# A change to a kernel

A Trainium2 kernel in raw Bass. Each change is traced through the code before it is run; then its result is given, and at the end why.

## The inputs

From the reference program:

~~~python
D_MODEL = 1024
BATCH = 1
SEQ = 1024
DEPTH = 1
GRID_W = 64
CTX_LEN = 256
D_MIX = D_MODEL
D_MLSTM = D_MIX // 2
D_CONV = D_MIX - D_MLSTM
M_HEADS = 4
V_DIM = D_MLSTM // M_HEADS
QK_DIM = V_DIM // 2
D_QK = M_HEADS * QK_DIM
N_GATES = 4 * M_HEADS
CHUNK = 128
CONV_WIDTH = 31
N_EXPERTS = 64
TOP_K = 8
D_EXPERT = D_MODEL // 4
D_SHARED = D_EXPERT
ROUTE_SCALE = 2.5
EXPERT_BLOCK = 128
EPS = 1e-6
IN_SPLITS = (D_QK, 2 * D_QK, 2 * D_QK + D_MLSTM, 2 * D_QK + 2 * D_MLSTM,
             2 * D_QK + 2 * D_MLSTM + N_GATES, 2 * D_QK + 2 * D_MLSTM + N_GATES + D_CONV)
D_IN = 2 * D_QK + 2 * D_MLSTM + N_GATES + 2 * D_CONV
CHUNK_2 = 64
LEFT_CHUNKS = 8
BAND = LEFT_CHUNKS + 1
ATTN_HEADS = 8
HEAD_DIM = 64
D_ATTN = ATTN_HEADS * HEAD_DIM
MAX_REL = 256
REL_FUTURE = CHUNK_2 - 1
N_REL = REL_FUTURE + MAX_REL + 1
D_SSM = D_MODEL // 2
SSM_GROUP = 16
SSM_GROUPS = D_SSM // SSM_GROUP
SSM_STATE = 64
STEP_MIN = 0.001
STEP_MAX = 0.1
N_BRANCH = 2
N_GROUPS = 4
TOP_K_2 = 2
def setup_inputs(seed=0):
    out = dict(first_inputs(seed))
    for name, value in second_inputs(seed + 1).items():
        if name != "x":
            out[name + "_2"] = value
    return out
def setup_inputs(seed=0):
    import zlib
    import numpy as np
    out = dict(_drawn_inputs(seed))
    spreads = {}
    factors = {'conv_ln_b': 2.819,
     'mix_norm_gain_2': 3.657,
     'b_gate_2': 8.0,
     'q_gain_2': 8.0,
     'k_gain_2': 5.985,
     'rel_bias_2': 5.44,
     'ssm_lambda_re_2': 64.0,
     'ssm_log_step_2': 18.887,
     'ssm_b_re_2': 31.728,
     'ssm_b_im_2': 24.624,
     'ssm_c_re_2': 28.848,
     'ssm_c_im_2': 24.952,
     'b_glu_2': 23.275,
     'group_bias_2': 46.705,
     'expert_bias_2': 33.413,
     'ssm_lambda_im_2': 6.289,
     'ffn_norm_gain_2': 4.721}
    for name, (base, spread) in spreads.items():
        noise = np.random.default_rng([zlib.crc32(name.encode()), seed]).standard_normal(out[name].shape)
        drawn = base * np.exp(spread * noise) if base else spread * noise
        out[name] = jnp.asarray(drawn.astype(out[name].dtype))
    for name, factor in factors.items():
        out[name] = (out[name] * factor).astype(out[name].dtype)
    return out
~~~

## The kernel

This version passes the check below. Parts that the changes do not touch are left out, as marked.

~~~python
import math
from contextlib import ExitStack
import concourse.bass as bass
from concourse import mybir
F32 = mybir.dt.float32
F32R = mybir.dt.float32r
I32 = mybir.dt.int32
ACT = mybir.ActivationFunctionType
ALU = mybir.AluOpType
AX_X = mybir.AxisListType.X
P = 128
D = 1024
KD = D // P
T = 1024
# ... lines 15 to 37 left out
        self.sem, self.n = nc.alloc_semaphore(name), 0
    def then(self, ins):
        self.n += 1
        return ins.then_inc(self.sem, 1)
    def wait(self, eng):
        eng.wait_ge(self.sem, self.n)
    def link(self, eng, ins):
        self.then(ins)
        self.wait(eng)
# ... lines 47 to 50 left out
    s.nc, s.A, s.out = nc, A, out
    sb = lambda name, shape, dt=F32: nc.alloc_sbuf_tensor(name, shape, dt)
    s.psum = nc.alloc_psum_tensor("psum", [P, 8 * 512], F32)
    s.bank = [s.psum[:, i * 512:(i + 1) * 512] for i in range(8)]
    s.ident = sb("ident", [P, P])
# ... lines 56 to 73 left out
    s.dve_c = Chain(nc, "dve_own")
    s.pool_c = Chain(nc, "pool_own")
# ... lines 76 to 81 left out
def sem(s, name):
    s.sems.append(s.nc.alloc_semaphore(name))
    return s.sems[-1]
# ... lines 85 to 91 left out
    nc, A = s.nc, s.A
# ... lines 93 to 168 left out
            def _(act):
                act.wait_ge(vecs_ready, 1)
                act.activation(cond[:, :, :].rearrange("p k j -> p j k"),
                               s.vec2[:, 0:16].rearrange("p (j k) -> p j k", j=2), ACT.Silu).then_inc(cond_ready, 1)
# ... lines 173 to 203 left out
        self.s, self.at, self.slots, self.part, self.gain_row = s, at, slots, part, gain_row
# ... lines 205 to 208 left out
        A, s = self.s.A, self.s
# ... lines 210 to 232 left out
        to = self.part[:, j % 2, :]
# ... lines 234 to 250 left out
        section, half = 2 + j // 2, j % 2
# ... lines 252 to 273 left out
        normed, turned, moved_a, moved_v = (sem(s, f"{name}_{x}") for x in ("normed", "turned", "moved_a", "moved_v"))
# ... lines 275 to 334 left out
def stage_norm_rows(s, name, dst, gain, shift, rows_to, keep):
    nc = s.nc
    G = 4
    with nc.sbuf_tensor(f"{name}_xn", [P, NT, D], F32) as xn, nc.sbuf_tensor(f"{name}_gain", [P, D], F32) as gain_row, \
            nc.sbuf_tensor(f"{name}_shift", [P, D], F32) as shift_row, \
            nc.sbuf_tensor(f"{name}_ss", [P, NT], F32) as ss, nc.sbuf_tensor(f"{name}_rs", [P, NT], F32) as rs:
        inverted, rooted, spread = sem(s, f"{name}_inverted"), sem(s, f"{name}_rooted"), sem(s, f"{name}_spread")
        scaled, normed_v, normed_p = (sem(s, f"{name}_{x}") for x in ("scaled", "normed_v", "normed_p"))
        turned, moved_a, moved_v, kept, src_kept, shift_set = (sem(s, f"{name}_{x}") for x in ("turned", "moved_a", "moved_v", "kept", "src_kept", "shift_set"))
# ... lines 344 to 353 left out
            def _(sp):
                for t in range(NT):
                    sp.dma_start(keep[t * P:(t + 1) * P, :], s.x[:, t, :]).then_inc(src_kept, 16)
                for t in range(NT):
                    wait_normed(sp, t)
                    sp.dma_start(rows_to[t * P:(t + 1) * P, :], xn[:, t, :]).then_inc(kept, 16)
                sp.wait_ge(kept, 16 * NT)
                sp.wait_ge(src_kept, 16 * NT)
# ... lines 362 to 373 left out
            def _(pool):
                if shift:
                    pool.wait_ge(shift_set, 1)
                for t in range(NT):
                    if by_pool(t):
                        pool.wait_ge(scaled, t + 1)
                        pool.tensor_tensor(xn[:, t, :], xn[:, t, :], shift_row[:, :], ALU.add).then_inc(normed_p, 1)
# ... lines 381 to 427 left out
    for j, before in reversed(list(enumerate((8, 10, 12, 14, 16, 18, 42, 45)))):
        plan.insert(before, ("ada", j, 0))
    return plan
def stage_project(s):
    nc, A = s.nc, s.A
# ... lines 433 to 436 left out
    for kind, _, _ in plan:
# ... lines 438 to 441 left out
    with nc.sbuf_tensor("w_ring", [P, 2, KD, 512], F32) as ring:
# ... lines 443 to 449 left out
        with nc.Block() as block, nc.sbuf_tensor("b_gt", [P, 2, N_GT], F32) as b_gt, \
                nc.sbuf_tensor("w_gt", [P, KD, N_GT], F32) as w_gt, \
                nc.sbuf_tensor("ada_slot", [P, KD // 2, 512], F32) as slot, nc.sbuf_tensor("ada_part", [P, 2, 512], F32) as part, \
# ... lines 453 to 578 left out
            def _(pool):
                c = s.pool_c
                c.then(pool.memset(s.v_aug[:, :, :, DV:DV + 1], 1.0))
                pool.memset(s.upad[:, :, :, :], 0.0).then_inc(pads_set, 1)
                later.load(pool)
# ... lines 584 to 589 left out
    V = {n: nc.sbuf_tensor(f"g_{n}", [P, STEPS, 2, H1], F32) for n in ("LI", "FG", "AB", "MN", "BT", "TOT", "CM", "MT", "tmp", "tmp2")}
    with ExitStack() as ctx:
        V = {n: ctx.enter_context(v) for n, v in V.items()}
# ... lines 593 to 596 left out
        flat = lambda t: t[:, :, :, :].rearrange("p j d h -> p (j d h)")
# ... lines 598 to 636 left out
                c.link(dve, dve.tensor_scalar(flat(V["tmp"]), flat(V["MT"]), -1.0, None, ALU.mult))
                c.then(dve.tensor_tensor(flat(s.EI), M, flat(V["MT"]), ALU.subtract))
                c.then(dve.tensor_tensor(flat(s.EN), flat(V["tmp"]), flat(V["BT"]), ALU.subtract))
# ... lines 640 to 670 left out
            def _(pool):
                pool.wait_ge(e_ready, 1)
                pool.partition_all_reduce(flat(s.EM), flat(s.E), P, bass.bass_isa.ReduceOp.max).then_inc(e_max, 1)
def mixer_inputs(s):
    nc, A = s.nc, s.A
# ... lines 676 to 682 left out
            def _(sp):
                for t in range(NC):
                    sp.dma_start(ctx_tok[:, t, :], A["ctx"][0, t * P:(t + 1) * P, :]).then_inc(ctx_in, 16)
# ... lines 686 to 866 left out
    nc, A = s.nc, s.A
# ... lines 868 to 872 left out
        h_ready, turned, moved_v, moved_a = (sem(s, f"x_{x}") for x in ("h_ready", "turned", "moved_v", "moved_a"))
        mean_done, centred, squared, var_done, y_inv, y_root, y_ready = (sem(s, f"x_{x}") for x in ("mean_done", "centred", "squared", "var_done", "y_inv", "y_root", "y_ready"))
        with nc.Block() as block:
            @block.sync
            def _(sp):
                sp.dma_start(norm_g[:, :], A["mlstm_norm_g"].rearrange("a h v -> a (h v)").to_broadcast([P, D_V])).then_inc(ng_in, 16)
            @block.gpsimd
            def _(pool):
                pool.tensor_tensor(sqh[:, :, :], s.h, s.h, ALU.mult).then_inc(sq_ready, 1)
                pool.wait_ge(ng_in, 16)
                for t in range(NT):
                    pool.tensor_tensor(s.sig_o[:, t, :], s.sig_o[:, t, :], norm_g[:, :], ALU.mult).then_inc(gate_ready, 1)
# ... lines 885 to 959 left out
class Post:
    def __init__(self, s, name, y, post, stack, loaded=None, x_back=None):
# ... lines 962 to 964 left out
        self.ss = stack.enter_context(s.nc.sbuf_tensor(f"{name}_pss", [P, NT], F32))
# ... lines 966 to 969 left out
        one = self.ss[:, t:t + 1]
# ... lines 971 to 978 left out
    def add(self, eng, t):
        if self.loaded and t < 2:
            eng.wait_ge(*self.loaded)
        if self.x_back:
            eng.wait_ge(self.x_back[t], 16)
        eng.wait_ge(self.scaled, t + 1)
        x = self.s.x[:, t, :]
        eng.tensor_tensor(x, x, self.y[:, t % self.slots, :], ALU.add).then_inc(self.added[t % 2], 1)
    def vector(self, dve, t):
        one = self.ss[:, t:t + 1]
# ... lines 989 to 1017 left out
        R = lambda ap: ap.bitcast(F32R)
# ... lines 1019 to 1070 left out
            def _(pool):
                for k in range(1, KD, 2):
                    src_part(pool, k)
                if inline:
                    inline.gpsimd(pool)
# ... lines 1076 to 1120 left out
        for part, src in zip((self.GATE, self.UP), self.sources):
# ... lines 1122 to 1128 left out
def stage_route1(s, mo, gate, mask, shared):
    nc, A = s.nc, s.A
    E = mo.E
    with nc.sbuf_tensor("w_router", [P, KD, E], F32) as w, nc.sbuf_tensor("b_router", [P, E], F32) as b, \
            nc.sbuf_tensor("score", [P, NT, E], F32) as score, nc.sbuf_tensor("biased", [P, NT, E], F32) as biased, \
            nc.sbuf_tensor("rest", [P, NT, E], F32) as rest, nc.sbuf_tensor("top", [P, NT, 8], F32) as top, \
# ... lines 1135 to 1138 left out
            def _(sp):
                sp.dma_start(w[:, :, :], A["w_router"][0].rearrange("(p k) e -> p k e", p=P)).then_inc(w_in, 16)
                sp.dma_start(b[:, :], A["b_router"][0:1, :].to_broadcast([P, E])).then_inc(w_in, 16)
                shared.load(sp)
            @block.tensor
            def _(pe):
                pe.wait_ge(w_in, 32)
                for t in range(NT):
                    for k in range(KD):
                        last = pe.matmul(s.bank[0][:, t * E:(t + 1) * E], s.hT[:, k, t * P:(t + 1) * P], w[:, k, :],
                                         start=(k == 0), stop=(k == KD - 1))
                last.then_inc(logits_done, 1)
            @block.scalar
            def _(act):
                act.wait_ge(logits_done, 1)
                act.activation(score[:, :, :], s.bank[0][:, :].rearrange("p (t e) -> p t e", e=E), ACT.Sigmoid).then_inc(scored, 1)
# ... lines 1155 to 1182 left out
        scattered, read_back, turned, iotas = (sem(s, f"{name}_{x}") for x in ("scattered", "read_back", "tab_turned", "iotas"))
# ... lines 1184 to 1219 left out
            def _(act):
                if side:
                    side.scalar(act)
# ... lines 1223 to 1267 left out
def stage_experts(s, mo, start, idx_g, idx_s, row_w):
    nc = s.nc
    E, F, NB, name = mo.E, mo.F, mo.NB, mo.name
    KF = F // P
    R = lambda ap: ap.bitcast(F32R)
    with ExitStack() as stack:
# ... lines 1274 to 1285 left out
        gathered, turned, xh_ready, xl_ready = (sem(s, f"{name}_{x}") for x in ("gathered", "turned", "xh_ready", "xl_ready"))
        gu_done, silu_ready, hid_ready, hid_turned = (sem(s, f"{name}_{x}") for x in ("gu_done", "silu_ready", "hid_ready", "hid_turned"))
        hh_ready, hl_ready, down_done, y_ready = (sem(s, f"{name}_{x}") for x in ("hh_ready", "hl_ready", "down_done", "y_ready"))
# ... lines 1289 to 1307 left out
        with nc.Block() as block:
# ... lines 1309 to 1362 left out
            def _(pe):
# ... lines 1364 to 1366 left out
                def turn():
                    for k in range(KD):
                        last = pe.transpose(bx[k // 4][:, (k % 4) * P:(k % 4 + 1) * P], xg[:, k * P:(k + 1) * P], s.ident[:, :])
                        if k % 4 == 3:
                            last.then_inc(turned, 1)
# ... lines 1372 to 1383 left out
                def one(g, b):
# ... lines 1385 to 1417 left out
            def _(act):
# ... lines 1419 to 1435 left out
                def one(g):
# ... lines 1437 to 1462 left out
            def _(dve):
# ... lines 1464 to 1476 left out
                def one(g):
# ... lines 1478 to 1497 left out
class Shared:
    KF, Y = F1 // P, 4
# ... lines 1500 to 1509 left out
        A = self.s.A
# ... lines 1511 to 1562 left out
    nc, A = s.nc, s.A
# ... lines 1564 to 1586 left out
            def _(sp):
                for t in range(NT):
                    sp.dma_start(acc[:, t, :], mo.acc[t * P:(t + 1) * P, :]).then_inc(acc_in[t], 16)
                    sp.dma_start(s.x[:, t, :], x_kept[t * P:(t + 1) * P, :]).then_inc(x_back[t], 16)
            @block.scalar
            def _(act):
                for t in range(NT):
                    act.wait_ge(acc_in[t], 16)
                    post.scalar(act, t)
                    if t >= 1:
                        post.sum_x(act, t - 1)
                post.sum_x(act, NT - 1)
            @block.gpsimd
            def _(pool):
                post.gpsimd(pool)
            @block.vector
            def _(dve):
                for t in range(NT):
                    post.vector(dve, t)
# ... lines 1606 to 1614 left out
GRP, SG, SP_ = 32, 16, 64
GG = GRP // 2
L2 = 8
NCH = T // L2
# ... lines 1619 to 1622 left out
class RelativeBias:
# ... lines 1624 to 1628 left out
        self.row = stack.enter_context(s.nc.sbuf_tensor("rext", [H2, REXT + 1], F32))
# ... lines 1630 to 1640 left out
    def extend(self, dve):
        row, lo, hi = self.row, self.LO, self.LO + N_REL
        dve.wait_ge(self.rel_in, 16)
        self.s.dve_c.link(dve, dve.tensor_scalar(row[:, lo:hi], row[:, lo:hi], -1.0, None, ALU.mult))
        dve.tensor_copy(row[:, 0:lo], row[:, lo:lo + 1].to_broadcast([H2, lo])).then_inc(self.ext_ready, 1)
        dve.tensor_copy(row[:, hi:REXT + 1], row[:, hi - 1:hi].to_broadcast([H2, REXT + 1 - hi])).then_inc(self.ext_ready, 1)
    def mask(self, dve):
        dve.wait_ge(self.loaded, 16 * H2)
        self.s.dve_c.then(dve.memset(self.tile[0:CHUNK2, :, 0:CHUNK2], -NEG))
        self.s.dve_c.then(dve.memset(self.tile[CHUNK2:P, :, KEYS - CHUNK2:KEYS], -NEG))
class SsmParameters:
    LRE, LIM, STEP, MAG, ANG, SH, CH, AR, AI, FR, FI, T0, T1, T2, M8, NR = range(16)
    def __init__(self, s, stack):
        self.s = s
        sb = lambda name, shape: stack.enter_context(s.nc.sbuf_tensor(name, shape, F32))
        self.lam, self.step2 = sb("lam", [GG, 3, P]), sb("step2", [GG, 2])
        self.par = sb("par", [P, 16, GG])
        self.PW = sb("pw", [P, 2, L2 + 1, GG])
        self.ES = sb("ssm_ES", [P, GG * NCH])[:, :].rearrange("p (g n) -> p g n", g=GG)
        flat = s.x[:, :, :].rearrange("p t n -> p (t n)")
        n_v = 2 * GG * (L2 + 1) * SG
# ... lines 1662 to 1668 stand in the diff
        self.X = quarter(3).rearrange("p (a n) -> p a n", a=4)
        self.scratch = by_state(quarter(3))
        self.CN = self.B[:, 0]
        levels = NCH.bit_length() - 1
        self.turn = quarter(0)[:, 256:256 + 2 * levels * GG].rearrange("p (r l g) -> p r l g", r=2, l=levels)
        self.ins, self.b_in, self.c_in = (sem(s, f"s_{x}") for x in ("ins", "b_in", "c_in"))
        self.spread, self.lam_turned, self.act_in, self.act_out, self.c_turned = (
            sem(s, f"s_{x}") for x in ("spread", "lam_turned", "act_in", "act_out", "c_turned"))
    def p(self, i):
        return self.par[:, i, :]
    def mul(self, dve, o, a, b):
        self.s.dve_c.link(dve, dve.tensor_tensor(o, a, b, ALU.mult))
    def add(self, dve, o, a, b):
        self.s.dve_c.link(dve, dve.tensor_tensor(o, a, b, ALU.add))
    def sub(self, dve, o, a, b):
        self.s.dve_c.link(dve, dve.tensor_tensor(o, a, b, ALU.subtract))
    def complex_mul(self, dve, re, im, ar, ai, br, bi, t0, t1):
# ... lines 1686 to 1691 left out
    def wide_complex_mul(self, eng, c, re, im, ar, ai, br, bi, t0, t1):
        c.then(eng.tensor_tensor(t0, ar, br, ALU.mult))
        c.link(eng, eng.tensor_tensor(t1, ai, bi, ALU.mult))
        c.link(eng, eng.tensor_tensor(re, t0, t1, ALU.subtract))
        c.then(eng.tensor_tensor(t0, ar, bi, ALU.mult))
        c.link(eng, eng.tensor_tensor(t1, ai, br, ALU.mult))
        c.link(eng, eng.tensor_tensor(im, t0, t1, ALU.add))
    def tables(self, pool, tmp):
        c = self.s.pool_c
        wide = lambda x, n: x.rearrange("p (g o) -> p g o", o=1).to_broadcast([P, x.shape[1], n])
        part = lambda i, g, n: tmp[:, i, 0:g * n].rearrange("p (g n) -> p g n", g=g)
        for d in range(L2 + 1):
            pr, pi = wide(self.PW[:, 0, d, :], SG), wide(self.PW[:, 1, d, :], SG)
            cr, ci = self.CT[:, 0], self.CT[:, 1]
            t0, t1 = part(0, GG, SG), part(1, GG, SG)
# ... lines 1707 to 1714 left out
        for l in range(NCH.bit_length() - 1):
            n = 1 << l
            for g in range(0, GG, GG // 2):
                gs = slice(g, g + GG // 2)
                self.wide_complex_mul(pool, c, self.EC[:, gs, n:2 * n], self.ES[:, gs, n:2 * n], self.EC[:, gs, 0:n], self.ES[:, gs, 0:n],
                                      wide(self.turn[:, 0, l, gs], n), wide(self.turn[:, 1, l, gs], n), part(0, GG // 2, n), part(1, GG // 2, n))
    def load(self, sp):
        A = self.s.A
        sp.dma_start(self.lam[:, 0, :], A["ssm_lambda_re_2"][0].rearrange("(g two) p -> g (two p)", two=2)).then_inc(self.ins, 16)
        sp.dma_start(self.lam[:, 1, :], A["ssm_lambda_im_2"][0].rearrange("(g two) p -> g (two p)", two=2)).then_inc(self.ins, 16)
        sp.dma_start(self.step2[:, :], A["ssm_log_step_2"][0].rearrange("(g two) -> g two", two=2)).then_inc(self.ins, 16)
# ... lines 1726 to 1774 left out
        for part in TWO_PI:
# ... lines 1776 to 1819 left out
    def inputs(self, dve):
        wide = lambda x, n: x.rearrange("p (g o) -> p g o", o=1).to_broadcast([P, GG, n])
# ... lines 1822 to 1824 left out
def stage_qkv(s, qT, kT, v_tok, q_tok, k_tok, bias, ssm):
    nc, A = s.nc, s.A
    w_src = A["w_in_2"][0].rearrange("(k p) n -> p k n", p=P)
    toks = (q_tok, k_tok, v_tok)
    with nc.sbuf_tensor("w2_ring", [P, 2, KD, 512], F32) as ring, nc.sbuf_tensor("qk_ss", [P, 2, NT * H2], F32) as ss:
        w_ready = [sem(s, f"a_w{i}") for i in range(3)]
        done, copied_v, copied_a, squared, inverted, rooted = (sem(s, f"a_{x}") for x in ("done", "copied_v", "copied_a", "squared", "inverted", "rooted"))
        normed, turned, moved_v, moved_a = (sem(s, f"a_{x}") for x in ("normed", "turned", "moved_v", "moved_a"))
        sq = (qT, kT)
        flat = lambda x: x[:, :, :].rearrange("p a b -> p (a b)")
# ... lines 1835 to 1869 left out
            def _(pool):
                for g in range(2):
                    pool.wait_ge(copied_v, NT // 2 * (g + 1))
                    pool.wait_ge(copied_a, NT // 2 * (g + 1))
                    pool.tensor_tensor(flat(sq[g]), flat(toks[g]), flat(toks[g]), ALU.mult).then_inc(squared, 1)
# ... lines 1875 to 1928 left out
class Attention:
# ... lines 1930 to 1934 left out
        self.least, self.sums = sb("least", [P, 2]), sb("sums_a", [P, 2, H2])
# ... lines 1936 to 1948 left out
    def score(self, pe, p):
# ... lines 1950 to 1953 left out
        for a in range(0, n, 512):
            w = min(512, n - a)
            for h in range(2):
                lanes = slice(h * HD, h * HD + HD)
# ... lines 1958 to 1961 left out
    def turn(self, pe, u):
        s, (n, _) = self.s, self.keys(u // 2)
# ... lines 1964 to 2015 left out
        n, _ = self.keys(u // 2)
# ... lines 2017 to 2024 left out
        n, _ = self.keys(u // 2)
# ... lines 2026 to 2058 left out
        n, _ = self.keys(u // 2)
# ... lines 2060 to 2069 left out
    def move_first(self, act, u):
        n, _ = self.keys(u // 2)
# ... lines 2072 to 2075 left out
        act.activation(self.prT[:, p % 2, u % 2, 0:w], self.s.bank[4][:, 0:w], ACT.Copy).then_inc(self.moved_a, 1)
    def move_inverse(self, act, i):
# ... lines 2078 to 2080 left out
        act.activation(self.invT[:, :, :], self.s.bank[5].rearrange("p (j q) -> p j q", j=H2 // 2), ACT.Copy).then_inc(self.inv_moved, 1)
# ... lines 2082 to 2093 left out
def stage_attention(s, qT, kT, v_tok, bias, yT, ssm):
    with ExitStack() as stack:
        at = Attention(s, stack, qT, kT, v_tok, bias, yT)
        tmp = stack.enter_context(s.nc.sbuf_tensor("ssm_tmp", [P, 2, GG // 2 * NCH // 2], F32))
        with s.nc.Block() as block:
            @block.gpsimd
            def _(pool):
                ssm.tables(pool, tmp)
            @block.tensor
            def _(pe):
                at.tensor(pe)
            @block.vector
            def _(dve):
                at.vector(dve)
            @block.scalar
            def _(act):
                at.scalar(act)
def attention2(s, yT, ssm):
    nc = s.nc
    s.gain_q_set = sem(s, "gain_q_set")
    with ExitStack() as ctx:
        sb = lambda name, shape: ctx.enter_context(nc.sbuf_tensor(name, shape, F32))
        s.gain_q = sb("gain_q", [P, 1])
        qT, kT, v_tok = sb("qT2", [P, 4, T]), sb("kT2", [P, 4, T]), sb("v2_tok", [P, NT, D_A])
        q_tok = s.x[:, 0:NT // 2, :].rearrange("p t (a n) -> p (t a) n", a=2)
        k_tok = s.x[:, NT // 2:NT, :].rearrange("p t (a n) -> p (t a) n", a=2)
        bias = RelativeBias(s, ctx)
        stage_qkv(s, qT, kT, v_tok, q_tok, k_tok, bias, ssm)
        stage_attention(s, qT, kT, v_tok, bias.tile, yT, ssm)
def bank_group(i):
    return 2 * (i % GG) + i // GG
def groups_of(i):
# ... lines 2126 to 2250 stand in the diff
                        for two in range(2):
# ... lines 2252 to 2276 stand in the diff
                for k in range(4):
                    last = pe.matmul(s.bank[i], wglu[:, k, m * P:(m + 1) * P], zT[:, k, n * 512:(n + 1) * 512], start=(k == 0), stop=(k == 3))
                last.then_inc(glu_done, 1)
# ... lines 2280 to 2326 stand in the diff
                cols = slice(n * 512, (n + 1) * 512)
# ... lines 2328 to 2336 stand in the diff
                b = VEC["b_glu_2"] + m
                act.activation(yT[:, m, n * 512:(n + 1) * 512], s.bank[i], ACT.Sigmoid, bias=s.vec[:, b:b + 1]).then_inc(glu_sig, 1)
def ssm2(s, parameters):
    nc = s.nc
    yT = s.x[:, 4:8, :]
    with ExitStack() as ctx:
        sb = lambda name, shape: ctx.enter_context(nc.sbuf_tensor(name, shape, F32))
# ... lines 2344 to 2350 stand in the diff
    nc, A = s.nc, s.A
    with nc.sbuf_tensor("h_high", [P, KD, T], F32) as h_high, nc.sbuf_tensor("gw_high", [P, 2, KD, 2, P], F32) as w_high, \
            nc.sbuf_tensor("wb_ring", [P, 2, KD, P], F32) as wb, \
            nc.sbuf_tensor("branch_sig", [P, 2, 2, 512], F32) as sig, nc.sbuf_tensor("branch_tmp", [P, 2, 512], F32) as tmp:
        w, w_low = (x[:, 0:4, :].rearrange("p a n -> p (a n)").rearrange("p (q k b c) -> p q k b c", q=2, k=KD, b=2)
                    for x in (s.x, s.x_cut))
        w_ready = [sem(s, f"n_w{i}") for i in range(2)]
# ... lines 2358 to 2361 left out
        R = lambda ap: ap.bitcast(F32R)
        with nc.Block() as block:
# ... lines 2364 to 2399 left out
            def _(act):
                def cut(m):
# ... lines 2402 to 2404 left out
                    act.activation(R(w_high[:, m % 2]), w[:, m % 2], ACT.Copy).then_inc(w_cut, 1)
                cut(0)
                for k in range(KD):
                    act.activation(R(h_high[:, k, :]), s.hT[:, k, :], ACT.Copy).then_inc(h_cut, 1)
# ... lines 2409 to 2440 left out
def stage_route2(s, mo, gate, mask):
    nc, A = s.nc, s.A
    NL = NG2 + E2
    with nc.sbuf_tensor("w_r2", [P, KD, NL], F32) as w, nc.sbuf_tensor("b_r2", [P, NL], F32) as b, \
            nc.sbuf_tensor("l2", [P, NT, NL], F32) as lg, nc.sbuf_tensor("pg", [P, NT, 16], F32) as pg, \
            nc.sbuf_tensor("rest2", [P, NT, 16], F32) as rest, nc.sbuf_tensor("top2", [P, NT, 8], F32) as top, \
# ... lines 2447 to 2450 left out
        one = lambda x, n: x.rearrange("p (t o) -> p t o", o=1).to_broadcast([P, NT, n])
        with nc.Block() as block:
            @block.sync
            def _(sp):
                sp.dma_start(w[:, :, 0:NG2], A["w_group_router_2"][0].rearrange("(p k) e -> p k e", p=P)).then_inc(w_in, 16)
                sp.dma_start(w[:, :, NG2:NL], A["w_expert_router_2"][0].rearrange("(p k) e -> p k e", p=P)).then_inc(w_in, 16)
                sp.dma_start(b[:, 0:NG2], A["group_bias_2"].to_broadcast([P, NG2])).then_inc(w_in, 16)
                sp.dma_start(b[:, NG2:NL], A["expert_bias_2"].to_broadcast([P, E2])).then_inc(w_in, 16)
            @block.tensor
            def _(pe):
                pe.wait_ge(w_in, 64)
                for t in range(NT):
                    for k in range(KD):
                        last = pe.matmul(s.bank[0][:, t * NL:(t + 1) * NL], s.hT[:, k, t * P:(t + 1) * P], w[:, k, :],
                                         start=(k == 0), stop=(k == KD - 1))
                last.then_inc(logits_done, 1)
            @block.scalar
            def _(act):
                act.wait_ge(to_exp, 1)
                act.activation(eg[:, :, :], eg[:, :, :], ACT.Exp).then_inc(exped, 1)
                act.wait_ge(to_exp, 2)
                act.activation(gate[:, :, :], gate[:, :, :], ACT.Exp).then_inc(exped, 1)
# ... lines 2473 to 2514 left out
    nc, A = s.nc, s.A
# ... lines 2516 to 2532 left out
        def _(sp):
            sp.dma_start(s.out[0], mo.acc[0:T, :]).then_inc(out_stored, 16)
            sp.wait_ge(out_stored, 16)
def block2(s):
    nc, A = s.nc, s.A
# ... lines 2538 to 2540 left out
    with nc.sbuf_tensor("yaT", [P, 4, T], F32) as yaT:
        with ExitStack() as small:
            parameters = SsmParameters(s, small)
# ... lines 2544 to 2581 left out
~~~

## The check

Each version is built for the chip and then run in the instruction-level simulator with its race detector on. The run must end, and the outputs must be finite and agree with the reference within bounds. A version can fail by a data race, a semaphore race, a deadlock, NaN or inf, wrong values, a read of memory that it has not written, or a refusal by the build. The simulator fills memory that was never written with NaN and refuses most reads of bytes that still belong to an earlier tile.

## Change 1, to the kernel above

~~~diff
--- before.py
+++ after.py
@@ -1662,7 +1662,9 @@
         self.V = flat[:, 0:n_v].rearrange("p (r g d c) -> p r g d c", r=2, g=GG, d=L2 + 1)
         self.EC = flat[:, n_v:n_v + GG * NCH].rearrange("p (g n) -> p g n", g=GG)
         rest = n_v + GG * NCH
-        self.rot, self.dskip = flat[:, rest:rest + 512], flat[:, rest + 512:rest + 1024]
+        self.rot = flat[:, rest:rest + 1024].rearrange("p (i a n) -> p i a n", i=4, a=2)
+        self.zero = flat[SP_:P, rest + 1024:rest + 1536]
+        self.skip = flat[0:SG, rest + 1024:rest + 1536].rearrange("p (g c) -> p g c", g=GRP)
         quarter = lambda i: s.gpost[:, i // 2, (i % 2) * 512:(i % 2) * 512 + 512]
         by_state = lambda x: x.rearrange("p (r g c) -> p r g c", r=2, g=GG)
         self.B, self.BB, self.CT = (by_state(quarter(i)) for i in range(3))
@@ -2126,125 +2128,101 @@
     g = bank_group(4 * i)
     return slice(g, g + 7, 2)
 BANKS_BY_PARITY = tuple(4 * (i % 2) + i // 2 for i in range(8))
-def stage_ssm_tables(s, t):
-    nc, A = s.nc, s.A
-    q, WT, TM, MG = t["parameters"], t["WT"], t["TM"], t["MG"]
-    V, PW, BB = q.V, q.PW, q.BB
-    K16 = t["UT"][0:SG, :, :]
-    WN = t["SP"]
-    POOL_STEPS = range(6, L2)
-    with nc.sbuf_tensor("ssm_w_tmp", [P, 2, 2, GG, SG], F32) as w_tmp:
-        wide = lambda x, n: x.rearrange("p (g o) -> p g o", o=1).to_broadcast([P, GG, n])
-        d_in, tm_zero, tm_set = (sem(s, f"s_{x}") for x in ("d_in", "tm_zero", "tm_set"))
-        k_done, k_moved, w_built_v, w_built_p, w_turned, w_moved_a, w_moved_v = (
-            sem(s, f"s_{x}") for x in ("k_done", "k_moved", "w_built_v", "w_built_p", "w_turned", "w_moved_a", "w_moved_v"))
-        def inputs_of_step(eng, c, j, e):
-            re, im = (WN[:, r].rearrange("p g (j c) -> p g j c", j=L2)[:, :, j, :] for r in range(2))
-            q.wide_complex_mul(eng, c, re, im, BB[:, 0], BB[:, 1], wide(PW[:, 0, L2 - 1 - j, :], SG), wide(PW[:, 1, L2 - 1 - j, :], SG),
-                               w_tmp[:, e, 0], w_tmp[:, e, 1])
-        with nc.Block() as block:
-            @block.sync
-            def _(sp):
-                sp.dma_start(q.dskip, A["ssm_d_2"].to_broadcast([P, 512])).then_inc(d_in, 16)
-                sp.wait_ge(k_moved, 8)
-                sp.wait_ge(tm_zero, 1)
-                for j in range(L2):
-                    sp.dma_start(TM[j * SG:(j + 1) * SG, :, j * SG:P], K16[:, :, 0:P - j * SG]).then_inc(tm_set, 16)
-                sp.wait_ge(tm_set, 16 * L2)
-                sp.wait_ge(d_in, 16)
-            @block.gpsimd
-            def _(pool):
-                pool.memset(TM[:, :, :], 0.0).then_inc(tm_zero, 1)
-                for j in POOL_STEPS:
-                    inputs_of_step(pool, s.pool_c, j, 1)
-                pool.sem_inc(w_built_p, 1)
-            @block.tensor
-            def _(pe):
-                for i in range(0, GRP // 2, 4):
-                    for a in range(4):
-                        for two in range(2):
-                            x = i + a + two * GG
-                            g = bank_group(x)
-                            lanes = slice(two * SP_, two * SP_ + SP_)
-                            to = s.bank[x // 4][0:SG, a * P:(a + 1) * P]
-                            for r in range(2):
-                                last = pe.matmul(to, BB[lanes, r, g // 2, :], V[lanes, r, g // 2, 0:L2, :].rearrange("p d c -> p (d c)"),
-                                                 start=(r == 0), stop=(r == 1))
-                            if a == 3:
-                                last.then_inc(k_done, 1)
-                pe.wait_ge(w_built_v, 1)
-                pe.wait_ge(w_built_p, 1)
-                pe.wait_ge(k_moved, 8)
-                for i in range(8):
-                    for a in range(4):
-                        r, g = divmod(i * 4 + a, GG)
-                        last = pe.transpose(s.bank[i][:, a * P:(a + 1) * P], WN[:, r, g, :], s.ident[:, :])
-                    last.then_inc(w_turned, 1)
-            turned = WT[:, :, :].rearrange("p a n -> p (a n)")
-            @block.scalar
-            def _(act):
-                for n, i in enumerate(BANKS_BY_PARITY):
-                    act.wait_ge(k_done, n + 1)
-                    act.activation(K16[:, groups_of(i), :], s.bank[i][0:SG, :].rearrange("p (g n) -> p g n", g=4), ACT.Copy).then_inc(k_moved, 1)
-                for i in range(0, 8, 2):
-                    act.wait_ge(w_turned, i + 1)
-                    act.activation(turned[:, i * 512:(i + 1) * 512], s.bank[i], ACT.Copy).then_inc(w_moved_a, 1)
-            @block.vector
-            def _(dve):
-                c = s.dve_c
-                for j in range(POOL_STEPS.start):
-                    inputs_of_step(dve, c, j, 0)
-                dve.sem_inc(w_built_v, 1)
-                c.link(dve, dve.tensor_copy(MG[:, :, :], wide(q.p(q.M8), NCH)))
-                c.link(dve, dve.memset(MG[:, :, 0:1], 0.0))
-                for i in range(1, 8, 2):
-                    dve.wait_ge(w_turned, i + 1)
-                    dve.tensor_copy(turned[:, i * 512:(i + 1) * 512], s.bank[i]).then_inc(w_moved_v, 1)
-                dve.wait_ge(w_moved_a, 4)
-                dve.wait_ge(w_moved_v, 4)
 def stage_ssm(s, t, yT):
     nc, A = s.nc, s.A
-    WT, TM, MG, R, SP, UT = (t[n] for n in ("WT", "TM", "MG", "R", "SP", "UT"))
     q = t["parameters"]
-    V, EC, ES, rot, dskip = q.V, q.EC, q.ES, q.rot, q.dskip
-    U = t["U"][:, :].rearrange("p (g j c) -> p g j c", g=GRP, j=L2)
-    wu = SP[:, :, :, :].rearrange("p r g n -> p (r g n)").rearrange("p (k n) -> p k n", k=KD)
-    Y = WT[:, :, :].rearrange("p a n -> p (a n)").rearrange("p (t c) -> p t c", t=L2)
-    zT = R[:, :, :, :].rearrange("p r g n -> p (r g n)").rearrange("p (m t) -> p m t", m=4)
-    tmp = WT[:, :, :].rearrange("p a n -> p (a n)")
+    V, EC, ES, PW, BB = q.V, q.EC, q.ES, q.PW, q.BB
+    WT, TM, MG, R, SP, U, UT = (t[n] for n in ("WT", "TM", "MG", "R", "SP", "U", "UT"))
+    U_in = U[:, :].rearrange("p (g j c) -> p g j c", g=GRP, j=L2)
+    Y = U[:, :].rearrange("p (t n) -> p t n", t=L2)
+    K16, WN = UT[0:SG, :, :], SP
+    turned = WT[:, :, :].rearrange("p a n -> p (a n)")
+    n_prev = NCH - 1
+    part = [turned[:, i * 1024:(i + 1) * 1024].rearrange("p (g n) -> p g n", g=GG // 2)[:, :, 0:n_prev] for i in range(4)]
+    wu = R[:, :, :, :].rearrange("p r g n -> p (r g n)").rearrange("p (k n) -> p k n", k=KD)
+    zT = SP[:, :, :, :].rearrange("p r g n -> p (r g n)").rearrange("p (m t) -> p m t", m=4)
     wglu = MG[:, :, :].rearrange("p g n -> p (g n)").rearrange("p (k n) -> p k n", k=4)
-    wu_in, u_done, u_moved, u_turned, ut_moved, du_ready = (sem(s, f"u_{x}") for x in ("wu_in", "u_done", "u_moved", "u_turned", "ut_moved", "du_ready"))
-    loc_done, rotated, sp_ready, y_done, y_ready, gelu_ready = (sem(s, f"u_{x}") for x in ("loc_done", "rotated", "sp_ready", "y_done", "y_ready", "gelu_ready"))
-    z_turned, z_moved, glu_in, glu_done, glu_sig, scanned = (sem(s, f"u_{x}") for x in ("z_turned", "z_moved", "glu_in", "glu_done", "glu_sig", "scanned"))
+    w_tmp = q.rot[:, :, :, :].rearrange("p i a n -> p (i a n)").rearrange("p (e i g c) -> p e i g c", e=2, i=2, g=GG)
+    wide = lambda x, n: x.rearrange("p (g o) -> p g o", o=1).to_broadcast([P, GG, n])
+    half = lambda b: slice(b * GG // 2, (b + 1) * GG // 2)
+    POOL_STEPS = range(6, L2)
+    k_done, k_moved, k_ready, d_in, tm_zero, tm_set = (sem(s, f"s_{x}") for x in ("k_done", "k_moved", "k_ready", "d_in", "tm_zero", "tm_set"))
+    w_built_v, w_built_p, w_turned, w_moved = (sem(s, f"s_{x}") for x in ("w_built_v", "w_built_p", "w_turned", "w_moved"))
+    wu_in, u_done, u_moved, u_turned, ut_moved = (sem(s, f"u_{x}") for x in ("wu_in", "u_done", "u_moved", "u_turned", "ut_moved"))
+    loc_done, loc_read, parts_ready, rotated, scanned = (sem(s, f"u_{x}") for x in ("loc_done", "loc_read", "parts_ready", "rotated", "scanned"))
+    cross_ready, sp_ready, y_done, gelu_ready = (sem(s, f"u_{x}") for x in ("cross_ready", "sp_ready", "y_done", "gelu_ready"))
+    z_turned, z_moved_v, z_moved_a, glu_in, glu_done, glu_sig = (sem(s, f"u_{x}") for x in ("z_turned", "z_moved_v", "z_moved_a", "glu_in", "glu_done", "glu_sig"))
+    def inputs_of_step(eng, c, j, e):
+        re, im = (WN[:, r].rearrange("p g (j c) -> p g j c", j=L2)[:, :, j, :] for r in range(2))
+        q.wide_complex_mul(eng, c, re, im, BB[:, 0], BB[:, 1], wide(PW[:, 0, L2 - 1 - j, :], SG), wide(PW[:, 1, L2 - 1 - j, :], SG),
+                           w_tmp[:, e, 0], w_tmp[:, e, 1])
     with nc.Block() as block:
         @block.sync
         def _(sp):
             src = A["w_in_2"][0].rearrange("(k p) n -> p k n", p=P)
             for k in range(0, KD, 4):
                 sp.dma_start(wu[:, k:k + 4, :], src[:, k:k + 4, C2_U:C2_U + 512]).then_inc(wu_in, 16)
-            sp.wait_ge(scanned, 2)
+            sp.dma_start(q.skip.rearrange("p g c -> p (g c)"), A["ssm_d_2"].to_broadcast([SG, 512])).then_inc(d_in, 16)
+            sp.wait_ge(k_ready, 1)
+            sp.wait_ge(tm_zero, 1)
+            for j in range(L2):
+                sp.dma_start(TM[j * SG:(j + 1) * SG, :, j * SG:P], K16[:, :, 0:P - j * SG]).then_inc(tm_set, 16)
+            sp.wait_ge(scanned, 4)
             sp.dma_start(wglu, A["w_glu_2"][0].rearrange("(k p) n -> p k n", p=P)).then_inc(glu_in, 16)
         @block.gpsimd
         def _(pool):
-            pool.wait_ge(u_turned, 8)
-            d = dskip.rearrange("p (g c) -> p g c", g=GRP)
-            for j in range(L2):
-                pool.tensor_tensor(U[:, :, j, :], U[:, :, j, :], d, ALU.mult).then_inc(du_ready, 1)
+            c = s.pool_c
+            pool.memset(TM[:, :, :], 0.0).then_inc(tm_zero, 1)
+            for j in POOL_STEPS:
+                inputs_of_step(pool, c, j, 1)
+            pool.sem_inc(w_built_p, 1)
+            for i in range(8):
+                gs = slice(2 * i, 2 * i + 2)
+                pool.wait_ge(parts_ready, 2 * i + 1)
+                pool.tensor_tensor(R[:, 0, gs, :], q.rot[:, 0], q.rot[:, 1], ALU.add).then_inc(rotated, 1)
+                pool.wait_ge(parts_ready, 2 * i + 2)
+                pool.tensor_tensor(R[:, 1, gs, :], q.rot[:, 2], q.rot[:, 3], ALU.subtract).then_inc(rotated, 1)
+            for b in range(2):
+                pool.wait_ge(scanned, 2 * b + 1)
+                if b == 1:
+                    pool.wait_ge(sp_ready, 1)
+                pool.tensor_tensor(part[2], SP[:, 0, half(b), 0:n_prev], ES[:, half(b), 0:n_prev], ALU.mult).then_inc(cross_ready, 1)
         @block.tensor
         def _(pe):
+            for i in range(0, GRP // 2, 4):
+                for a in range(4):
+                    for two in range(2):
+                        x = i + a + two * GG
+                        g = bank_group(x)
+                        lanes = slice(two * SP_, two * SP_ + SP_)
+                        to = s.bank[x // 4][0:SG, a * P:(a + 1) * P]
+                        for r in range(2):
+                            last = pe.matmul(to, BB[lanes, r, g // 2, :], V[lanes, r, g // 2, 0:L2, :].rearrange("p d c -> p (d c)"),
+                                             start=(r == 0), stop=(r == 1))
+                        if a == 3:
+                            last.then_inc(k_done, 1)
             pe.wait_ge(wu_in, 32)
-            for j in range(L2):
+            for n, j in enumerate(BANKS_BY_PARITY):
+                pe.wait_ge(k_moved, n + 1)
                 for k in range(KD):
                     last = pe.matmul(s.bank[j], s.hT[:, k, j:T:L2], wu[:, k, :], start=(k == 0), stop=(k == KD - 1))
                 last.then_inc(u_done, 1)
-            pe.wait_ge(u_moved, L2)
             for i in range(8):
+                pe.wait_ge(u_moved, L2)
                 for a in range(4):
                     g = 4 * i + a
-                    last = pe.transpose(s.bank[i][:, a * P:(a + 1) * P], U[:, g].rearrange("p j c -> p (j c)"), s.ident[:, :])
+                    last = pe.transpose(s.bank[i][:, a * P:(a + 1) * P], U_in[:, g].rearrange("p j c -> p (j c)"), s.ident[:, :])
                 last.then_inc(u_turned, 1)
+            pe.wait_ge(w_built_v, 1)
+            pe.wait_ge(w_built_p, 1)
             for i in range(8):
-                pe.wait_ge(ut_moved, 8)
+                pe.wait_ge(ut_moved, i + 1)
+                for a in range(4):
+                    r, g = divmod(i * 4 + a, GG)
+                    last = pe.transpose(s.bank[i][:, a * P:(a + 1) * P], WN[:, r, g, :], s.ident[:, :])
+                last.then_inc(w_turned, 1)
+            for i in range(8):
+                pe.wait_ge(w_moved, 8)
                 for a in range(2):
                     gg = 2 * i + a
                     for r in range(2):
@@ -2252,25 +2230,37 @@
                             to = s.bank[i][two * SP_:(two + 1) * SP_, (2 * a + r) * P:(2 * a + r + 1) * P]
                             last = pe.matmul(to, WT[:, r * GG + gg, two * SP_:(two + 1) * SP_], UT[:, 2 * gg + two, :], start=True, stop=True)
                 last.then_inc(loc_done, 1)
-            pe.wait_ge(sp_ready, 2)
+            pe.wait_ge(tm_set, 16 * L2)
             for i in range(8):
-                pe.wait_ge(rotated, 8)
+                pe.wait_ge(loc_read, i + 1)
+                pe.matmul(s.bank[i], q.zero[:, 0:P], q.zero, start=True, stop=False)
                 for a in range(4):
                     g = bank_group(4 * i + a)
-                    lanes = slice((g % 2) * SP_, (g % 2) * SP_ + SP_)
-                    to = s.bank[i][:, a * P:(a + 1) * P]
-                    pe.matmul(to, UT[:, g, :], TM[:, g, :], start=True, stop=False)
+                    pe.matmul(s.bank[i][:, a * P:(a + 1) * P], UT[:, g, :], TM[:, g, :], start=False, stop=False)
+            def outputs(m):
+                pe.wait_ge(sp_ready, m // 2 + 1)
+                for a in range(4):
                     for r in range(2):
-                        last = pe.matmul(to, SP[lanes, r, g // 2, :], V[lanes, r, g // 2, 1:L2 + 1, :].rearrange("p d c -> p (d c)"),
-                                         start=False, stop=(r == 1))
+                        for two in range(2):
+                            x = 4 * m + a + two * GG
+                            g = bank_group(x)
+                            lanes = slice(two * SP_, two * SP_ + SP_)
+                            last = pe.matmul(s.bank[x // 4][:, a * P:(a + 1) * P], R[lanes, r, g // 2, :],
+                                             V[lanes, r, g // 2, 1:L2 + 1, :].rearrange("p d c -> p (d c)"), start=False, stop=(r == 1))
                 last.then_inc(y_done, 1)
-            for j in range(L2):
-                pe.wait_ge(gelu_ready, j + 1)
-                pe.wait_ge(y_ready, 8)
-                for m in range(4):
-                    last = pe.transpose(s.bank[j][:, m * P:(m + 1) * P], Y[:, j, m * P:(m + 1) * P], s.ident[:, :])
-                last.then_inc(z_turned, 1)
-            pe.wait_ge(z_moved, L2)
+            def turn(m):
+                pe.wait_ge(gelu_ready, 2 * m + 2)
+                for j in range(L2):
+                    last = pe.transpose(s.bank[m + 4 * (j // 4)][:, (j % 4) * P:(j % 4 + 1) * P], Y[:, j, m * P:(m + 1) * P], s.ident[:, :])
+                    if j % 4 == 3:
+                        last.then_inc(z_turned, 1)
+            outputs(0)
+            for m in range(1, 4):
+                outputs(m)
+                turn(m - 1)
+            turn(3)
+            pe.wait_ge(z_moved_v, 4)
+            pe.wait_ge(z_moved_a, 4)
             pe.wait_ge(glu_in, 16)
             for i in range(8):
                 m, n = divmod(i, 2)
@@ -2280,47 +2270,57 @@
         @block.vector
         def _(dve):
             c = s.dve_c
-            for j in range(L2):
-                dve.wait_ge(u_done, j + 1)
-                dve.tensor_copy(U[:, :, j, :], s.bank[j].rearrange("p (g c) -> p g c", g=GRP)).then_inc(u_moved, 1)
+            for j in range(POOL_STEPS.start):
+                inputs_of_step(dve, c, j, 0)
+            dve.sem_inc(w_built_v, 1)
+            c.then(dve.memset(q.zero, 0.0))
+            dve.wait_ge(d_in, 16)
+            one = s.ident[0:SG, 0:SG].rearrange("p (o c) -> p o c", o=1).to_broadcast([SG, GRP, SG])
+            c.link(dve, dve.tensor_tensor(q.skip, q.skip, one, ALU.mult))
+            dve.wait_ge(k_moved, 8)
+            dve.tensor_tensor(K16[:, :, 0:SG], K16[:, :, 0:SG], q.skip, ALU.add).then_inc(k_ready, 1)
+            c.link(dve, dve.tensor_copy(MG[:, :, :], wide(q.p(q.M8), NCH)))
+            c.then(dve.memset(MG[:, :, 0:1], 0.0))
+            for n, j in enumerate(BANKS_BY_PARITY):
+                dve.wait_ge(u_done, n + 1)
+                dve.tensor_copy(U_in[:, :, j, :], s.bank[j].rearrange("p (g c) -> p g c", g=GRP)).then_inc(u_moved, 1)
+            dve.wait_ge(tm_set, 16 * L2)
             for i in range(8):
                 dve.wait_ge(u_turned, i + 1)
                 dve.tensor_copy(UT[:, 4 * i:4 * i + 4, :].rearrange("p g n -> p (g n)"), s.bank[i]).then_inc(ut_moved, 1)
-            t0, t1 = (rot[:, i * 256:(i + 1) * 256].rearrange("p (a n) -> p a n", a=2) for i in range(2))
+            dve.wait_ge(w_built_p, 1)
             for i in range(8):
                 dve.wait_ge(loc_done, i + 1)
                 got = s.bank[i].rearrange("p (a r n) -> p a r n", a=2, r=2)
                 gs = slice(2 * i, 2 * i + 2)
-                c.then(dve.tensor_tensor(t0, got[:, :, 0, :], EC[:, gs, :], ALU.mult))
-                c.link(dve, dve.tensor_tensor(t1, got[:, :, 1, :], ES[:, gs, :], ALU.mult))
-                c.link(dve, dve.tensor_tensor(R[:, 0, gs, :], t0, t1, ALU.add))
-                c.then(dve.tensor_tensor(t0, got[:, :, 1, :], EC[:, gs, :], ALU.mult))
-                c.link(dve, dve.tensor_tensor(t1, got[:, :, 0, :], ES[:, gs, :], ALU.mult))
-                dve.tensor_tensor(R[:, 1, gs, :], t0, t1, ALU.subtract).then_inc(rotated, 1)
-                dve.wait_ge(rotated, i + 1)
+                if i >= 1:
+                    dve.wait_ge(rotated, 2 * i - 1)
+                dve.tensor_tensor(q.rot[:, 0], got[:, :, 0, :], EC[:, gs, :], ALU.mult)
+                dve.tensor_tensor(q.rot[:, 1], got[:, :, 1, :], ES[:, gs, :], ALU.mult).then_inc(parts_ready, 1)
+                if i >= 1:
+                    dve.wait_ge(rotated, 2 * i)
+                dve.tensor_tensor(q.rot[:, 2], got[:, :, 1, :], EC[:, gs, :], ALU.mult)
+                dve.tensor_tensor(q.rot[:, 3], got[:, :, 0, :], ES[:, gs, :], ALU.mult).then_inc(parts_ready, 1)
+                dve.wait_ge(parts_ready, 2 * i + 2)
+                dve.sem_inc(loc_read, 1)
             f = lambda x: x.rearrange("p g n -> p (g n)")
-            for r in range(2):
-                dve.tensor_tensor_scan(f(SP[:, r]), f(MG[:, :, :]), f(R[:, r]), 0.0, ALU.mult, ALU.add).then_inc(scanned, 1)
-            dve.wait_ge(scanned, 2)
-            n = NCH - 1
-            a, b = (tmp[:, i * 2048:(i + 1) * 2048].rearrange("p (g n) -> p g n", g=GG)[:, :, 0:n] for i in range(2))
-            c.then(dve.tensor_tensor(a, SP[:, 0, :, 0:n], EC[:, :, 0:n], ALU.mult))
-            c.link(dve, dve.tensor_tensor(b, SP[:, 1, :, 0:n], ES[:, :, 0:n], ALU.mult))
-            c.link(dve, dve.tensor_tensor(a, a, b, ALU.subtract))
-            c.link(dve, dve.tensor_tensor(b, SP[:, 0, :, 0:n], ES[:, :, 0:n], ALU.mult))
-            c.link(dve, dve.tensor_tensor(R[:, 0, :, 0:n], SP[:, 1, :, 0:n], EC[:, :, 0:n], ALU.mult))
-            c.link(dve, dve.tensor_tensor(SP[:, 1, :, 1:NCH], R[:, 0, :, 0:n], b, ALU.add))
-            c.then(dve.memset(SP[:, :, :, 0:1], 0.0))
-            c.link(dve, dve.tensor_copy(SP[:, 0, :, 1:NCH], a))
-            dve.sem_inc(sp_ready, 2)
-            dve.wait_ge(du_ready, L2)
-            for i in range(8):
-                dve.wait_ge(y_done, i + 1)
-                to = Y.rearrange("p t (g c) -> p g t c", g=GRP)[:, groups_of(i)]
-                dve.tensor_tensor(to, s.bank[i].rearrange("p (g t c) -> p g t c", g=4, t=L2), U[:, groups_of(i)], ALU.add).then_inc(y_ready, 1)
-            for j in range(L2):
-                dve.wait_ge(z_turned, j + 1)
-                dve.tensor_copy(zT[:, :, j:T:L2], s.bank[j].rearrange("p (m n) -> p m n", m=4)).then_inc(z_moved, 1)
+            for b in range(2):
+                gs = half(b)
+                dve.wait_ge(rotated, 8 * b + 8)
+                for r in range(2):
+                    dve.tensor_tensor_scan(f(SP[:, r, gs]), f(MG[:, gs, :]), f(R[:, r, gs]), 0.0, ALU.mult, ALU.add).then_inc(scanned, 1)
+                dve.wait_ge(scanned, 2 * b + 2)
+                c.then(dve.tensor_tensor(part[0], SP[:, 0, gs, 0:n_prev], EC[:, gs, 0:n_prev], ALU.mult))
+                c.link(dve, dve.tensor_tensor(part[1], SP[:, 1, gs, 0:n_prev], ES[:, gs, 0:n_prev], ALU.mult))
+                c.then(dve.memset(R[:, :, gs, 0:1], 0.0))
+                c.then(dve.tensor_tensor(R[:, 0, gs, 1:NCH], part[0], part[1], ALU.subtract))
+                c.link(dve, dve.tensor_tensor(part[3], SP[:, 1, gs, 0:n_prev], EC[:, gs, 0:n_prev], ALU.mult))
+                dve.wait_ge(cross_ready, b + 1)
+                dve.tensor_tensor(R[:, 1, gs, 1:NCH], part[3], part[2], ALU.add).then_inc(sp_ready, 1)
+                dve.wait_ge(sp_ready, b + 1)
+            for m in range(4):
+                dve.wait_ge(z_turned, 2 * m + 1)
+                dve.tensor_copy(zT[:, m, :].rearrange("p (n j) -> p j n", j=L2)[:, 0:4], s.bank[m].rearrange("p (j n) -> p j n", j=4)).then_inc(z_moved_v, 1)
             for i in range(8):
                 m, n = divmod(i, 2)
                 dve.wait_ge(glu_sig, i + 1)
@@ -2328,9 +2328,24 @@
                 c.then(dve.tensor_tensor(yT[:, m, cols], yT[:, m, cols], zT[:, m, cols], ALU.mult))
         @block.scalar
         def _(act):
-            act.wait_ge(y_ready, 8)
-            for j in range(L2):
-                act.activation(Y[:, j, :], Y[:, j, :], ACT.Gelu_apprx_tanh).then_inc(gelu_ready, 1)
+            for n, i in enumerate(BANKS_BY_PARITY):
+                act.wait_ge(k_done, n + 1)
+                act.activation(K16[:, groups_of(i), :], s.bank[i][0:SG, :].rearrange("p (g n) -> p g n", g=4), ACT.Copy).then_inc(k_moved, 1)
+            for i in range(8):
+                act.wait_ge(w_turned, i + 1)
+                act.activation(turned[:, i * 512:(i + 1) * 512], s.bank[i], ACT.Copy).then_inc(w_moved, 1)
+            def move(m):
+                act.wait_ge(z_turned, 2 * m + 2)
+                act.wait_ge(sp_ready, 2)
+                act.activation(zT[:, m, :].rearrange("p (n j) -> p j n", j=L2)[:, 4:8], s.bank[m + 4].rearrange("p (j n) -> p j n", j=4), ACT.Copy).then_inc(z_moved_a, 1)
+            for m in range(4):
+                act.wait_ge(y_done, m + 1)
+                for i in (m, m + 4):
+                    act.activation(Y.rearrange("p t (g c) -> p g t c", g=GRP)[:, groups_of(i)], s.bank[i].rearrange("p (g t c) -> p g t c", g=4, t=L2),
+                                   ACT.Gelu_apprx_tanh).then_inc(gelu_ready, 1)
+                if m >= 1:
+                    move(m - 1)
+            move(3)
             for i in range(8):
                 m, n = divmod(i, 2)
                 act.wait_ge(glu_done, i + 1)
@@ -2344,7 +2359,6 @@
         t = {"WT": sb("ssm_WT", [P, 2 * GG, P]), "TM": sb("ssm_TM", [P, GRP, P]), "MG": sb("ssm_MG", [P, GG, NCH]),
              "SP": sb("ssm_SP", [P, 2, GG, NCH]), "U": sb("ssm_U", [P, GRP * P]), "UT": sb("ssm_UT", [P, GRP, P]),
              "parameters": parameters}
-        stage_ssm_tables(s, t)
         t["R"] = sb("ssm_R", [P, 2, GG, NCH])
         stage_ssm(s, t, yT)
 def stage_branches(s, yaT, ysT, mT):
~~~

### Trace

1. Diff in order.
 - `SsmParameters`: `rot` grows to four [2,128] pieces; `dskip` is replaced by `zero` (partitions 64..127) and `skip` (partitions 0..15).
 - `stage_ssm_tables` is removed and folded into `stage_ssm`. `w_tmp` now lies in `rot`, `wu` in `R`, `zT` in `SP`, `Y` in `U`, and `part[0..3]` in `WT`.
 - SP queue: skip load, TM loads, `wglu` after `scanned` 4.
 - Pool: TM zero, two input steps, rotation sums, one cross product per half.
 - PE: K, U, turns, W turns, local states, zero matmul plus TM, `outputs(m)`, `turn(m)`.
 - DVE: parts, half scans, states into `R`. ACT: K moves, W moves, gelu from PSUM, half of the zT moves.

2. Space inside `s.x`. n_v = 2*16*9*16 = 4608 and EC takes 2048, so `rest` = 6656. `rot` ends at 7680, `zero` and `skip` at 8192, and `s.x` has 8*1024 = 8192 columns. It fits exactly. `w_tmp` is 2*2*16*16 = 1024, the size of `rot`. `t` keeps the same tensors and the old 4 KiB temporary is gone, so no growth. `yT` covers columns 4096..8191, over the V tail, EC, `rot` and `zero`. Its first write waits `glu_done`, after PE's last V read; PE reached it through `z_moved_v`, which follows every EC and `rot` use.

3. K phase. For i=0, x is 0..3 and 16..19, so banks 0 and 4 fill. Increments come at a=3, bank 0 then 4, then 1, 5, and so on, which is `BANKS_BY_PARITY` = 0,4,1,5,2,6,3,7. ACT reads in that order. The U matmuls wait `k_moved` n+1 and take the same bank order, so each overwrites a bank already read. DVE uses the same order for `u_done`.

4. Skip term. Is D applied to the right elements? K16[c, g, 0:16] is lag 0, input c, output c'. `skip` holds d[g,c'] on 16 partitions, multiplied by ident[c,c'], so only the diagonal is added. TM places K16 on each diagonal block, so UT@TM yields u*d once. The old `du` term is gone from both Pool and the output add. `d_in` is waited before the multiply, `k_moved` 8 before the add, and the TM DMAs wait `k_ready` and `tm_zero`. The multiply is linked.

5. UT over K16. The DMAs read K16 in partitions 0..15 while DVE will overwrite UT. `dve.wait_ge(tm_set, 16 * L2)` = 128 is the full count of eight DMAs, so all have landed. SP needs only `k_ready` and `tm_zero`, both issued earlier: no cycle.

6. W turns. WN is in SP, built by DVE (j 0..5) and Pool (j 6,7), each ending in a linked operation before `sem_inc`. PE waits both. Bank i is free at `ut_moved` i+1. ACT moves to WT; PE waits `w_moved` 8 before local states. `wu` in R was read before that. Pool first writes R after `parts_ready` 1, which follows `loc_done`, hence after all U matmuls.

7. `rot` handshake. Could DVE overwrite pieces that Pool is still reading?
 - i=0: Pool's `w_tmp[:, 1]` is pieces 2,3; `dve.wait_ge(w_built_p, 1)` stands before the loop.
 - i=1: pieces 0,1 wait `rotated` 1, pieces 2,3 wait `rotated` 2.
 - i=7: 13 and 14. Pool's adds for i=6 make exactly 13 and 14.
 Pool waits `parts_ready` 2i+1 and 2i+2, up to 16, and R receives got0*EC+got1*ES and got1*EC-got0*ES as before.

8. The first product of each pair has no increment of its own. Is it done when the second's increment arrives? The Trainium skill's PSUM page calls the VectorE queue strict FIFO, and its VectorE page says a held-free next operation may start earlier and that a read after write needs a semaphore. Here a semaphore is waited, on the later operation of one in-order pipeline and of equal size, so the earlier product retires first. Whether the race detector credits an earlier unmarked operation is not printed for DVE; PE groups in the passing code rely on `last.then_inc` for it. A residual doubt remains. The MG column memset before the scan rests on the same inference through `parts_ready`.

9. Bank reuse for outputs. `loc_read` follows `dve.wait_ge(parts_ready, 2 * i + 2)`, after all four reads of bank i. PE then writes the zero matmul with K=64 from partition 64 on both operands, start=True over 128x512. All has_written bits of the bank are cleared then set with zeros, so TM matmuls with start=False add. Without it four start=True groups would clear each other's bits. `q.zero` was memset before a `c.link`, so it is complete.

10. Row tiles. In `outputs`, two=0 goes to bank m and two=1 to bank m+4, so half-array row tiles of different position never share a bank. For m=3, a=3: x=15 and 31, banks 3 and 7, g=30 and 31, R index 15. TM wrote bank i, column a with the same `bank_group(4*i+a)`.

11. Scans by halves. b=0 needs R groups 0..7: `rotated` 8 is i=0..3. b=1 needs 16. MG is 0 at n=0 of every group, so splitting loses no carry. `scanned` 1 and 3 are the real scans of each half, which Pool waits. Pool's part[2] in b=1 also waits `sp_ready` 1, after DVE read the old one. part[0], part[1] are rewritten only after linked reads; WT was last read before `loc_done` 8. The results match: real SP0*EC-SP1*ES, imaginary SP1*EC+SP0*ES, shifted by one, column 0 zeroed. R is written only after the half's scans finished.

12. `outputs(m)` waits `sp_ready` m//2+1: m=0,1 use indices 0..7, m=2,3 use 8..15. `wglu` waits `scanned` 4, after the last MG read; its size is 4*512 = 2048 = MG.

13. Tail order. ACT: gelu banks 0,4; 1,5; move(0). PE: outputs(0), outputs(1), turn(0) at `gelu_ready` 2. turn(m) writes banks m and m+4, both already read. Channels m*128.. are groups 8m..8m+7, even from bank m, odd from m+4. move(0) waits `z_turned` 2 and `sp_ready` 2; DVE reaches `sp_ready` 2 without ACT. The last, turn(3), waits 8, and ACT has issued 8 before move(3). No cycle.

14. zT in SP. DVE writes j 0..3 after its own `sp_ready` 2; ACT's j 4..7 wait `sp_ready` 2, which follows `cross_ready` 2 and so Pool's SP read. Time index n*8+j matches `hT[:, k, j:T:L2]`. GLU waits 4 and 4. ACT overwriting U with Y follows `y_done`, long after U's transposes.

15. Forecast. No unordered access, cycle or wrong formula was found. The riskiest new access is Pool's read of `rot[:, 0]`, whose writer carries no increment; it is closed by `parts_ready` on the following DVE operation, given in-order completion. Next riskiest is accumulation onto the zeroed bank, closed by the zero matmul with `start=True`. A race report over the unmarked products is the main remaining way to fail. The version is expected to pass.

Verdict before the run: it passes the check (chance of passing: 80 in 100).

### Result

The version failed with a data race.

~~~text
PsumBankConflict: PSUM bank conflict (core 0): PE WRITE(psum) and the earlier PE WRITE(psum) both use PSUM bank 0, partitions 0-31, and nothing orders them: the earlier instruction is PE instruction #7353 and engine PE is only synchronized with PE instructions through #7352. PSUM collision: two Tensor Engine matmuls from different row tiles (stationary operands at SBUF partitions 64 and 0, tiling mode 64x128) write the same PSUM bank quadrant (partitions 0-127 and 0-127) without ordering. The PE array runs different row tiles of one tiling mode concurrently; on trn2 this is NRT error 1004 (PSUM_COLLISION) at 4 or more fp32 columns per matmul and silently wrong sums at 1-2 columns.
Prior Instruction I-12459 :  PE Matmult wait:S[u_loc_read]>=1 out=[dt.float32@psum_set:[[4096, 128], [1, 512]]] in=[dt.float32@x_set+531968:[[8192, 64], [1, 512]], dt.float32@x_set+531968:[[8192, 64], [1, 128]]] start_tensor_calc=True stop_tensor_calc=False tile_size=(64, 128) tile_position=(64, 0) 
Current Instruction I-12507 :  PE Matmult wait:S[u_sp_ready]>=1 out=[dt.float32@psum_set:[[4096, 128], [1, 128]]] in=[dt.float32@x_set+16:[[8192, 64], [1, 128]], dt.float32@ssm_R_set:[[4096, 64], [1, 128]]] start_tensor_calc=False stop_tensor_calc=False tile_size=(64, 128) tile_position=(0, 0) 
~~~

## Why change 1 failed

Another version passed the same check. Against the failing version (the hunks that bear on the fault; one other is left out):

~~~diff
--- before.py
+++ after.py
@@ -1663,7 +1663,6 @@
         self.EC = flat[:, n_v:n_v + GG * NCH].rearrange("p (g n) -> p g n", g=GG)
         rest = n_v + GG * NCH
         self.rot = flat[:, rest:rest + 1024].rearrange("p (i a n) -> p i a n", i=4, a=2)
-        self.zero = flat[SP_:P, rest + 1024:rest + 1536]
         self.skip = flat[0:SG, rest + 1024:rest + 1536].rearrange("p (g c) -> p g c", g=GRP)
         quarter = lambda i: s.gpost[:, i // 2, (i % 2) * 512:(i % 2) * 512 + 512]
         by_state = lambda x: x.rearrange("p (r g c) -> p r g c", r=2, g=GG)
@@ -2233,11 +2235,12 @@
             pe.wait_ge(tm_set, 16 * L2)
             for i in range(8):
                 pe.wait_ge(loc_read, i + 1)
-                pe.matmul(s.bank[i], q.zero[:, 0:P], q.zero, start=True, stop=False)
                 for a in range(4):
                     g = bank_group(4 * i + a)
-                    pe.matmul(s.bank[i][:, a * P:(a + 1) * P], UT[:, g, :], TM[:, g, :], start=False, stop=False)
+                    last = pe.matmul(s.bank[i][:, a * P:(a + 1) * P], UT[:, g, :], TM[:, g, :], start=True, stop=True)
+                last.then_inc(within_done, 1)
             def outputs(m):
+                pe.wait_ge(within_moved, m + 5)
                 pe.wait_ge(sp_ready, m // 2 + 1)
                 for a in range(4):
                     for r in range(2):
@@ -2246,7 +2249,7 @@
                             g = bank_group(x)
                             lanes = slice(two * SP_, two * SP_ + SP_)
                             last = pe.matmul(s.bank[x // 4][:, a * P:(a + 1) * P], R[lanes, r, g // 2, :],
-                                             V[lanes, r, g // 2, 1:L2 + 1, :].rearrange("p d c -> p (d c)"), start=False, stop=(r == 1))
+                                             V[lanes, r, g // 2, 1:L2 + 1, :].rearrange("p d c -> p (d c)"), start=(r == 0), stop=(r == 1))
                 last.then_inc(y_done, 1)
             def turn(m):
                 pe.wait_ge(gelu_ready, 2 * m + 2)
@@ -2273,7 +2276,6 @@
             for j in range(POOL_STEPS.start):
                 inputs_of_step(dve, c, j, 0)
             dve.sem_inc(w_built_v, 1)
-            c.then(dve.memset(q.zero, 0.0))
             dve.wait_ge(d_in, 16)
             one = s.ident[0:SG, 0:SG].rearrange("p (o c) -> p o c", o=1).to_broadcast([SG, GRP, SG])
             c.link(dve, dve.tensor_tensor(q.skip, q.skip, one, ALU.mult))
@@ -2318,7 +2320,15 @@
                 dve.wait_ge(cross_ready, b + 1)
                 dve.tensor_tensor(R[:, 1, gs, 1:NCH], part[3], part[2], ALU.add).then_inc(sp_ready, 1)
                 dve.wait_ge(sp_ready, b + 1)
+            def add(m):
+                dve.wait_ge(y_done, m + 1)
+                dve.wait_ge(within_moved, m + 5)
+                for i in (m, m + 4):
+                    dve.tensor_tensor(by_group(i), bank_by_group(i), by_group(i), ALU.add).then_inc(y_ready, 1)
+            add(0)
             for m in range(4):
+                if m < 3:
+                    add(m + 1)
                 dve.wait_ge(z_turned, 2 * m + 1)
                 dve.tensor_copy(zT[:, m, :].rearrange("p (n j) -> p j n", j=L2)[:, 0:4], s.bank[m].rearrange("p (j n) -> p j n", j=4)).then_inc(z_moved_v, 1)
             for i in range(8):
@@ -2338,11 +2348,13 @@
                 act.wait_ge(z_turned, 2 * m + 2)
                 act.wait_ge(sp_ready, 2)
                 act.activation(zT[:, m, :].rearrange("p (n j) -> p j n", j=L2)[:, 4:8], s.bank[m + 4].rearrange("p (j n) -> p j n", j=4), ACT.Copy).then_inc(z_moved_a, 1)
+            for i in range(8):
+                act.wait_ge(within_done, i + 1)
+                act.activation(by_group(i), bank_by_group(i), ACT.Copy).then_inc(within_moved, 1)
             for m in range(4):
-                act.wait_ge(y_done, m + 1)
-                for i in (m, m + 4):
-                    act.activation(Y.rearrange("p t (g c) -> p g t c", g=GRP)[:, groups_of(i)], s.bank[i].rearrange("p (g t c) -> p g t c", g=4, t=L2),
-                                   ACT.Gelu_apprx_tanh).then_inc(gelu_ready, 1)
+                for a, i in enumerate((m, m + 4)):
+                    act.wait_ge(y_ready, 2 * m + a + 1)
+                    act.activation(by_group(i), by_group(i), ACT.Gelu_apprx_tanh).then_inc(gelu_ready, 1)
                 if m >= 1:
                     move(m - 1)
             move(3)
~~~

The zero matmul and the state matmuls in `outputs` use different row tiles on one bank. `pe.matmul(s.bank[i], q.zero[:, 0:P], q.zero, ...)` has both operands at partitions 64..127, so its row tile is 64: the printed offset 531968 is 64·8192 + 7680. In `outputs(0)`, the first matmul (`two=0`) has lanes 0..63, row tile 0, and writes `s.bank[0]`. Banks 0..3 each get this pair; banks 4..7 get `two=1`, row tile 64 again.

The zero matmul has no increment. `sp_ready` 1 follows DVE's whole local-state loop, so it covers PE through `loc_done` 8, likely #7352. The zero matmul is #7353. The full-height TM matmuls between them carry no increment either.

The rule comes from the PSUM page and the message: different row tiles may not write one bank quadrant at the same time. The repair is a cure: the zero matmul goes, TM uses `start=True, stop=True`, ACT copies each bank out into `by_group(i)` (its definition is not printed), and `pe.wait_ge(within_moved, m + 5)` precedes `start=(r == 0)`; DVE then adds each bank to its copy.

An overlap on a chip would raise error 1004. Whether one can happen across the intervening full-array matmuls and the wait is not settled by any page, and is not run.

The trace in hindsight. Step 10 went wrong: "half-array row tiles of different position never share a bank". It compared only `two=0` with `two=1` inside `outputs`. Step 9 had already recorded "K=64 from partition 64 on both operands" for a write to every bank, and did not carry it forward. Setting `self.zero = flat[SP_:P, ...]` beside `lanes = slice(two * SP_, two * SP_ + SP_)` for `two=0`, bank m, shows rows 64 against rows 0 in banks 0..3. The removed code had no half-height zero matmul. Its TM matmuls had K=128, and `bank_group(4 * i + a)` is even throughout banks 0..3 and odd throughout banks 4..7, so the half-height matmuls of one bank all had the same row tile.

Step 15 then called the accumulation "closed by the zero matmul", which is the instruction at fault; `start=True` settles the written bits, not the ordering. Its statement that no unordered access was found, and the forecast of a pass, fall with step 10.

Step 8's doubt over the unmarked products in `q.rot` was not what was reported. The passing version keeps those lines and passed the check; that settles nothing for the chip.

To carry over. When a change adds a matmul with fewer than 128 contraction rows, list the row tile (start partition of its operands) of every matmul into each bank it writes, across all loops, and require a wait or an explicit drain between any two of one tiling mode that write the same bank quadrant and whose row tiles differ.
